# A change to a kernel

A Trainium2 kernel in Tile. Each change is traced through the code before it is run; then its result is given, and at the end why.

## The inputs

From the reference program:

~~~python
D_MODEL = 2048
BATCH = 1
SEQ = 256
DEPTH = 1
LRU_WIDTH = D_MODEL // 2
LRU_HEADS = 8
LRU_BLOCK = LRU_WIDTH // LRU_HEADS
LRU_CONV = 4
LRU_C = 8.0
N_HEADS = 8
N_KV_HEADS = 2
GQA = N_HEADS // N_KV_HEADS
HEAD_DIM = (D_MODEL - LRU_WIDTH) // N_HEADS
ATTN_WIDTH = N_HEADS * HEAD_DIM
KV_WIDTH = N_KV_HEADS * HEAD_DIM
MIX_WIDTH = LRU_WIDTH + ATTN_WIDTH
N_BRANCH = 3
CMP_BLOCK = 32
CMP_STRIDE = 16
SEL_BLOCK = 64
N_SEL = 16
N_LOCAL_SEL = 2
WINDOW = 512
Q_BLOCK = 128
IN_WIDTH = 2 * LRU_WIDTH + ATTN_WIDTH + 6 * KV_WIDTH + N_BRANCH * N_HEADS
D_FF = 3 * D_MODEL
FFN_CONV = 3
EPS = 1e-6
NEG_INF = -1e30
FORCE_SCORE = 1e4
kernel_name = 'hymba_rglru_nsa_convffn_block'
~~~

The reference program's inputs, by name, type and shape:

~~~text
x: float32 [1, 256, 2048]
g_mix: float32 [1, 2048]
w_in: float32 [1, 2048, 4632]
lru_conv_w: float32 [1, 4, 1024]
lru_conv_b: float32 [1, 1024]
lru_wa: float32 [1, 8, 128, 128]
lru_ba: float32 [1, 1024]
lru_wx: float32 [1, 8, 128, 128]
lru_bx: float32 [1, 1024]
lru_lambda: float32 [1, 1024]
cmp_pe_k: float32 [1, 32, 128]
cmp_w1_k: float32 [1, 4096, 128]
cmp_b1_k: float32 [1, 128]
cmp_w2_k: float32 [1, 128, 128]
cmp_pe_v: float32 [1, 32, 128]
cmp_w1_v: float32 [1, 4096, 128]
cmp_b1_v: float32 [1, 128]
cmp_w2_v: float32 [1, 128, 128]
g_lru_out: float32 [1, 1024]
g_attn_out: float32 [1, 1024]
w_out: float32 [1, 2048, 2048]
g_ffn: float32 [1, 2048]
w_up: float32 [1, 2048, 12288]
ffn_conv_w: float32 [1, 3, 6144]
ffn_conv_b: float32 [1, 6144]
w_down: float32 [1, 6144, 2048]
g_final: float32 [2048]
~~~

## The kernel

This version passes the check below.

~~~python
from collections import deque
from contextlib import ExitStack
import concourse.bass as bass
import concourse.tile as tile
from concourse import mybir
from concourse._compat import with_exitstack
from concourse.masks import make_causal_mask, make_identity
F32 = mybir.dt.float32
F32R = mybir.dt.float32r
AF = mybir.ActivationFunctionType
OP = mybir.AluOpType
AX = mybir.AxisListType
P = 128
S = 256
NB = S // P
D = 2048
KT = D // P
LRU = 1024
HEADS = 8
KVH = 2
GQA = HEADS // KVH
FF = 3 * D
NC = 15
CB = 32
CS = 16
EPS = 1e-6
NEG = -1e30
QSCALE = 128 ** -0.5
LOAD = 2048
PART = 1024
LOOK_LOAD = 5
LOOK_SPLIT = 2
FF_CUT = 3
PACE = 655
TAIL = 8
C_X, C_G, C_Q, C_KC, C_VC, C_KS, C_VS, C_KW, C_VW, C_BG = (
    0, 1024, 2048, 3072, 3328, 3584, 3840, 4096, 4352, 4608)
class Part:
    def __init__(self, load, k0, nk, cols, mm, post):
        self.load, self.k0, self.nk, self.cols = load, k0, nk, cols
        self.mm, self.post, self.pre = mm, post, None
        self.hi = self.lo = None
        self.lo_first = False
class Lane:
    def __init__(self):
        self.tasks, self.due = deque(), 0
    def add(self, task):
        self.tasks.append(task)
    def run(self, now):
        while self.tasks and self.due <= now:
            try:
                self.due = max(self.due, now - PACE) + next(self.tasks[0])
            except StopIteration:
                self.tasks.popleft()
    def drain(self):
        for t in self.tasks:
            for _ in t:
                pass
        self.tasks.clear()
@with_exitstack
def hymba_block(ctx, tc, x, g_mix, w_in, lru_conv_w, lru_conv_b, lru_wa, lru_ba, lru_wx, lru_bx, lru_lambda,
                cmp_pe_k, cmp_w1_k, cmp_b1_k, cmp_w2_k, cmp_pe_v, cmp_w1_v, cmp_b1_v, cmp_w2_v,
                g_lru_out, g_attn_out, w_out, g_ffn, w_up, ffn_conv_w, ffn_conv_b, w_down, g_final, out):
    nc = tc.nc
    PSUM = bass.MemoryType.PSUM
    pool = lambda name, bufs=1, **kw: ctx.enter_context(tc.tile_pool(name=name, bufs=bufs, **kw))
    cst = pool("cst")
    resp = pool("res")
    acts = pool("acts", 2 * KT // 4)
    rawp = pool("raw", 3)
    hip = pool("hi", 4)
    lop = pool("lo", 4)
    sm = pool("sm", 2)
    ev = pool("ev", 1)
    ps_mm = pool("ps_mm", 2, space=PSUM)
    ps_s = pool("ps_s", 2, space=PSUM)
    ps_t = pool("ps_t", 2, space=PSUM)
    mm = nc.tensor.matmul
    tt = nc.vector.tensor_tensor
    stt = nc.vector.scalar_tensor_tensor
    ts = nc.vector.tensor_scalar
    act = nc.scalar.activation
    ident = cst.tile([P, P], F32, name="ident")
    make_identity(nc, ident)
    xr = resp.tile([P, NB, D], F32, name="xr")
    x3 = x[0].rearrange("(b p) c -> p b c", p=P)
    def load_x(cg):
        nc.sync.dma_start(xr[:, :, cg * 512:(cg + 1) * 512], x3[:, :, cg * 512:(cg + 1) * 512])
    gm_row = cst.tile([KT, P], F32, name="gm_row")
    load_x(0)
    nc.scalar.dma_start(gm_row, g_mix[0].rearrange("(k p) -> k p", p=P))
    warm = rawp.tile([P, LOAD], F32, name="raw")[:, :256]
    nc.vector.memset(warm, 0.0)
    wps = ps_s.tile([P, 512], F32, name="s")
    for _ in range(4):
        mm(wps[:, :256], lhsT=warm[:, :P], rhs=warm, start=True, stop=True)
    mixctx, cmpctx = ExitStack(), ExitStack()
    mix = mixctx.enter_context(tc.tile_pool(name="mix", bufs=1))
    cmpp = cmpctx.enter_context(tc.tile_pool(name="cmpp", bufs=1))
    rows = cmpp.tile([98, P], F32, name="rows")
    frow = cmpp.tile([96, 2, P], F32, name="frow")
    perow = cmpp.tile([64, P], F32, name="perow")
    r128 = lambda v: v.rearrange("(k p) -> k p", p=P)
    def load_vectors():
        q = nc.gpsimd
        q.dma_start(perow[0:32], cmp_pe_k[0])
        q.dma_start(perow[32:64], cmp_pe_v[0])
        q.dma_start(rows[80:81], cmp_b1_k)
        q.dma_start(rows[81:82], cmp_b1_v)
        q.dma_start(rows[0:32], lru_conv_w[0].rearrange("t (k p) -> (t k) p", p=P))
        for r, v in ((32, lru_conv_b), (40, lru_ba), (48, lru_bx), (56, lru_lambda), (64, g_lru_out), (72, g_attn_out)):
            q.dma_start(rows[r:r + 8], r128(v[0]))
        q.dma_start(rows[82:98], r128(g_ffn[0]))
        q.dma_start(frow[:, 0], ffn_conv_w[0, 0:2].rearrange("t (k p) -> (t k) p", p=P))
        q.dma_start(frow[0:48, 1], r128(ffn_conv_w[0, 2]))
        q.dma_start(frow[48:96, 1], r128(ffn_conv_b[0]))
    load_vectors()
    ones = cst.tile([P, 1], F32, name="ones")
    nc.vector.memset(ones, 1.0)
    cmask = cst.tile([P, P], F32, name="cmask")
    make_causal_mask(nc, cmask, mask_val=NEG)
    cval = cst.tile([P, NB, NC], F32, name="cval")
    cneg = cst.tile([P, NB, NC], F32, name="cneg")
    nc.vector.memset(cval, 1.0)
    for b in range(NB):
        nc.gpsimd.affine_select(cval[:, b], cval[:, b], compare_op=OP.is_ge, fill=0.0, base=b * P - (CB - 1),
                                pattern=[[-CS, NC]], channel_multiplier=1)
    ts(cneg, cval, -1.0, -NEG, op0=OP.add, op1=OP.mult)
    gm = cst.tile([P, KT], F32, name="gm")
    vec = cst.tile([P, 98], F32, name="vec")
    fvec = cst.tile([P, 2, 96], F32, name="fvec")
    pe = cst.tile([P, 64], F32, name="pe")
    cols = lambda dst, src, n: (lambda t: (nc.tensor.transpose(t[:, :n], src, ident[:n, :n]),
                                           nc.vector.tensor_copy(dst, t[:, :n])))(ps_t.tile([P, 512], F32, name="pt"))
    cols(gm, gm_row, KT)
    conv_w = lambda tap, t: vec[:, tap * 8 + t:tap * 8 + t + 1]
    conv_b = lambda t: vec[:, 32 + t:33 + t]
    g_lru = lambda t: vec[:, 64 + t:65 + t]
    g_att = lambda t: vec[:, 72 + t:73 + t]
    g_ff = lambda t: vec[:, 82 + t:83 + t]
    f_w = lambda tap, t: fvec[:, tap // 2, (tap % 2) * 48 + t:(tap % 2) * 48 + t + 1]
    f_b = lambda t: fvec[:, 1, 48 + t:49 + t]
    def inv_sqrt(v, y):
        w = v.shape[-1]
        r = sm.tile([P, w], F32, name="rms_r")
        t = sm.tile([P, w], F32, name="rms_t")
        nc.vector.reciprocal(r, v)
        tc.keep_in_program_order(act(r, r, AF.Sqrt))
        if w == 1:
            stt(t, r, v, r, op0=OP.mult, op1=OP.mult)
        else:
            tt(t, r, r, op=OP.mult)
            tt(t, t, v, op=OP.mult)
        ts(t, t, -0.5, 1.5, op0=OP.mult, op1=OP.add)
        tt(y, r, t, op=OP.mult)
    def inv_rms(total, n, name):
        v = sm.tile(total.shape, F32, name="rms_v")
        y = cst.tile(total.shape, F32, name=name)
        ts(v, total, 1.0 / n, EPS, op0=OP.mult, op1=OP.add)
        inv_sqrt(v, y)
        return y
    def across(rs, name):
        t = ps_t.tile([P, 512], F32, name="pt")
        for b in range(NB):
            mm(t[:, b * P:(b + 1) * P], lhsT=rs[:, b:b + 1].to_broadcast([P, P]), rhs=ident, start=True, stop=True)
        r = cst.tile([P, S], F32, name=name)
        nc.vector.tensor_copy(r, t[:, :S])
        return r
    def over_pair(r):
        return r.unsqueeze(1).to_broadcast([P, 2, S])
    def split_new():
        return acts.tile([P, 4, 2, S], F32R, name="act")
    def scratch_new():
        return split_new().bitcast(F32)
    def two_parts(*jobs):
        for dst, src, gain in jobs:
            act(dst[:, 0], src, AF.Copy, **({} if gain is None else {"scale": gain}))
        for dst, src, gain in jobs:
            hi, lo = dst[:, 0].bitcast(F32), dst[:, 1]
            if gain is None:
                tt(lo, src, hi, op=OP.subtract)
            else:
                stt(lo, src, gain, hi, op0=OP.mult, op1=OP.subtract)
    def transpose_in(cg, g, dst):
        for pair in range(2):
            t = ps_t.tile([P, 512], F32, name="pt")
            for j in range(2):
                c = cg * 512 + (pair * 2 + j) * P
                for b in range(NB):
                    nc.tensor.transpose(t[:, j * S + b * P:j * S + (b + 1) * P], xr[:, b, c:c + P], ident)
            two_parts(*[(dst[:, pair * 2 + j], t[:, j * S:(j + 1) * S], g(cg * 4 + pair * 2 + j)) for j in range(2)])
    junk = cst.tile([P, 512], mybir.dt.bfloat16, name="junk")
    def squares(dst, cg):
        for b in range(NB):
            tc.keep_in_program_order(
                act(junk, xr[:, b, cg * 512:(cg + 1) * 512], AF.Square, accum_out=dst[:, b, cg:cg + 1]))
    parts = []
    lanes = {n: Lane() for n in ("x", "att", "lru", "gate")}
    def group(w, c0, ncols, kts, mm_fn, post, cuts=None, row0=0):
        part_k = PART // ncols
        load_k = LOAD // ncols // part_k * part_k
        cuts = cuts or [min(load_k, kts - k) for k in range(0, kts, load_k)]
        state, mine = {}, []
        for i, n in enumerate(cuts):
            k = sum(cuts[:i])
            src = w[row0 + k * P:row0 + (k + n) * P, c0:c0 + ncols].rearrange("(k p) c -> p k c", p=P)
            ld = {"src": src, "n": n, "cols": ncols, "k0": k, "tile": None, "room": None}
            for j in range(0, n, part_k):
                m = min(part_k, n - j)
                mine.append(Part(ld, k + j, m, ncols, (mm_fn, state, kts), post if k + j + m == kts else None))
        for i, p in enumerate(mine):
            p.lo_first = i > 0 and (len(mine) - 1 - i) % 2 == 0
        parts.extend(mine)
        return mine
    def emit_load(ld):
        size = ld["n"] * ld["cols"]
        room, at = ld["room"] or ({}, 0)
        t = room["t"] if at else rawp.tile([P, LOAD], F32, name="raw")
        room["t"] = t
        ld["tile"] = t[:, at:at + size].rearrange("p (k c) -> p k c", k=ld["n"])
        nc.sync.dma_start(ld["tile"], ld["src"])
    def emit_split(p):
        if p.pre:
            p.pre()
        i = p.k0 - p.load["k0"]
        src = p.load["tile"][:, i:i + p.nk].rearrange("p k c -> p (k c)")
        hi = hip.tile([P, PART], F32R, name="hi")
        lo = lop.tile([P, PART], F32R, name="lo")
        n = p.nk * p.cols
        act(hi[:, :n], src, AF.Copy)
        tt(lo[:, :n], src, hi[:, :n].bitcast(F32), op=OP.subtract)
        p.hi = hi[:, :n].rearrange("p (k c) -> p k c", k=p.nk)
        p.lo = lo[:, :n].rearrange("p (k c) -> p k c", k=p.nk)
    def run_stream():
        il = isp = 0
        now = 0
        for i, p in enumerate(parts):
            while il < len(parts) and il <= i + LOOK_LOAD:
                if parts[il].load["tile"] is None:
                    emit_load(parts[il].load)
                if il in on_load:
                    on_load[il]()
                il += 1
            while isp < len(parts) and isp <= i + (1 if i < 9 else LOOK_SPLIT if i < len(parts) - 9 else 3):
                emit_split(parts[isp])
                isp += 1
            fn, state, kts = p.mm
            for j in range(p.nk):
                fn(p, j, p.k0 + j, state, kts)
                now += PACE * p.cols // 256
                if p.post and j == p.nk - 1:
                    p.post(state)
                for lane in lanes.values():
                    lane.run(now)
    on_load = {}
    def mm_weights_still(src):
        def fn(p, j, k, st, kts):
            if k == 0:
                st["ps"] = ps_mm.tile([P, 2, 512], F32, name="mm")
            tiles = [(i, m) for i in range(p.nk) for m in range(2)]
            order = [(low,) + t for low in ((True, False) if p.lo_first else (False, True)) for t in tiles]
            n = len(order) // p.nk
            for low, i, m in order[j * n:(j + 1) * n]:
                o, kk = st["ps"][:, m], p.k0 + i
                a = src(kk)
                w = (p.lo if low else p.hi)[:, i, m * P:(m + 1) * P]
                if low:
                    mm(o[:, S:], lhsT=w, rhs=a[:, 0], start=False, stop=False)
                else:
                    mm(o, lhsT=w, rhs=a.rearrange("p a s -> p (a s)"), start=kk == 0, stop=kk == kts - 1)
        return fn
    def halves(dst, ps):
        t = ev.tile([P, 2, S], F32, name="ev")
        nc.scalar.copy(t, ps[:, :, S:])
        tt(dst, ps[:, :, :S], t, op=OP.add)
    def scaled_halves(dst, ps, rs):
        halves(dst, ps)
        tt(dst, dst, over_pair(shared[rs]), op=OP.mult)
    def normed(a, rs):
        nc.gpsimd.tensor_tensor(a, a, over_pair(shared[rs]), op=OP.mult)
    def mm_weights_move(src):
        def fn(p, j, k, st, kts):
            if k == 0:
                st["ps"] = ps_mm.tile([P, 2, 512], F32, name="mm")
            for b in range(NB):
                moving(st["ps"][:, b, :p.cols], src(k), b, p, j, k, kts)
        return fn
    def moving(o, a, b, p, j, k, kts, keep=lambda ins: ins):
        h, l = a[:, 0, b * P:(b + 1) * P], a[:, 1, b * P:(b + 1) * P]
        keep(mm(o, lhsT=h, rhs=p.hi[:, j], start=k == 0, stop=False))
        mm(o, lhsT=h, rhs=p.lo[:, j], start=False, stop=False)
        mm(o, lhsT=l, rhs=p.hi[:, j], start=False, stop=k == kts - 1)
    xT = []
    xss = cst.tile([P, NB, 4], F32, name="xss")
    shared = {}
    def ready_x(cg):
        xT.append(split_new())
        transpose_in(cg, lambda k: gm[:, k:k + 1], xT[cg])
    def norm_x():
        for cg in range(4):
            squares(xss, cg)
            yield 2000
        cols(pe, perow, 64)
        cols(vec, rows, 98)
        cols(fvec[:, 0], frow[:, 0], 96)
        cols(fvec[:, 1], frow[:, 1], 96)
        tot = sm.tile([P, NB], F32, name="tot")
        nc.vector.tensor_reduce(tot, xss, axis=AX.X, op=OP.add)
        shared["rs"] = inv_rms(tot, D, "rs")
        yield 3000
        shared["rsb"] = across(shared["rs"], "rsb")
        rsq = cst.tile([P, S], F32, name="rsbq")
        nc.vector.tensor_scalar_mul(rsq, shared["rsb"], QSCALE)
        shared["rsbq"] = rsq
        rsh = cst.tile([P, NB], F32, name="rsh")
        nc.vector.tensor_scalar_mul(rsh, shared["rs"], 0.5)
        shared["rsh"] = rsh
        yield from blocks(0)
        yield from blocks(1)
    tiles_of = lambda src: (lambda k: src[k // 4][:, k % 4])
    still_x, move_x = mm_weights_still(tiles_of(xT)), mm_weights_move(tiles_of(xT))
    kcat = mix.tile([P, KVH, 2, S], F32, name="kcat")
    vnat = [mix.tile([P, NB, 2, 256], F32R, name=f"vnat{i}") for i in range(2)]
    qT = mix.tile([P, HEADS, S], F32, name="qT")
    gates = mix.tile([P, NB, 24], F32, name="gates")
    kcmp = mix.tile([P, KVH * NC], F32, name="kcmp")
    vcmp = [mix.tile([NC, KVH, P], F32R, name=f"vcmp{i}") for i in range(2)]
    kvc = cmpp.tile([P, 2, KVH, S], F32, name="kvc")
    w2 = cmpp.tile([P, 2, P], F32, name="w2")
    kbs = [cmpp.tile([P, CB, 2, KVH * NC], F32R, name=f"kbs{i}") for i in range(2)]
    NST = 4 * KVH * NC
    def post_cmp_in(which):
        def post(st):
            halves(kvc[:, which], st["ps"])
        return post
    def blocks(which):
        tt(kvc[:, which], kvc[:, which], over_pair(shared["rsb"]), op=OP.mult)
        src = kvc[:, which].rearrange("p v (n l) -> p l v n", l=CS)
        yield 700
        kb = cmpp.tile([P, CB, KVH * NC], F32, name="kb")
        dst = kb.rearrange("p l (v n) -> p l v n", v=KVH)
        for half in range(2):
            for v in range(KVH):
                off = pe[:, which * CB + half * CS:which * CB + (half + 1) * CS]
                tt(dst[:, half * CS:(half + 1) * CS, v], src[:, :, v, half:half + NC],
                   off.unsqueeze(2).to_broadcast([P, CS, NC]), op=OP.add)
        yield 700
        act(kbs[which][:, :, 0], kb, AF.Copy)
        tt(kbs[which][:, :, 1], kb, kbs[which][:, :, 0].bitcast(F32), op=OP.subtract)
        yield 700
    def mm_cmp(which):
        def fn(p, j, k, st, kts):
            if k % 2:
                return
            if k == 0:
                st["ps"] = ps_s.tile([P, 512], F32, name="s")
            o = st["ps"][:NST, :2 * P]
            w = kbs[which][:, k:k + 2].rearrange("p l a n -> p (l a n)")
            for m, src in enumerate((p.hi, p.lo)):
                mm(o, lhsT=w, rhs=src[:, j:j + 2].rearrange("p k c -> p (k c)"), start=k == 0 and m == 0,
                   stop=k == kts - 2 and m == 1)
        return fn
    def post_cmp(which):
        n = KVH * NC
        def post(st):
            lanes["x"].add(finish_cmp(st["ps"]))
        def finish_cmp(ps):
            ho = cmpp.tile([NST, 2 * P], F32, name="ho")
            nc.vector.tensor_copy(ho, ps[:NST, :2 * P])
            yield 2000
            t = ps_t.tile([P, 512], F32, name="pt")
            nc.tensor.transpose(t[:, :NST], ho[:, P:], ident[:NST, :NST])
            nc.tensor.transpose(t[:, :NST // 2], ho[:NST // 2, :P], ident[:NST // 2, :NST // 2])
            h = cmpp.tile([P, n], F32, name="h")
            nc.vector.tensor_reduce(h, t[:, :NST].rearrange("p (a n) -> p n a", a=4), axis=AX.X, op=OP.add)
            hT = cmpp.tile([P, n], F32, name="hT")
            act(hT, h, AF.Gelu_apprx_tanh, bias=vec[:, 80 + which:81 + which])
            yield 4000
            t = ps_t.tile([P, 512], F32, name="pt")
            if which == 0:
                mm(t[:, :n], lhsT=w2[:, 0], rhs=hT, start=True, stop=True)
                nc.vector.tensor_copy(kcmp, t[:, :n])
            else:
                for v in range(KVH):
                    o = t[:NC, v * P:(v + 1) * P]
                    mm(o, lhsT=hT[:, v * NC:(v + 1) * NC], rhs=w2[:, 1], start=True, stop=True)
                src = t[:NC, :KVH * P].rearrange("p (v d) -> p v d", v=KVH)
                act(vcmp[0], src, AF.Copy)
                tt(vcmp[1], src, vcmp[0].bitcast(F32), op=OP.subtract)
                cmpctx.close()
                open_mixers()
        return post
    def post_keys(br):
        def post(st):
            scaled_halves(kcat[:, :, br], st["ps"], "rsb")
        return post
    ready = set()
    def post_values(br):
        def post(st):
            ready.add(br)
            for b in range(NB):
                act(vnat[0][:, b, br], st["ps"][:, b, :256], AF.Copy, scale=shared["rs"][:, b:b + 1])
            if br == 1:
                for b in range(NB):
                    act(gates[:, b], st["ps"][:, b, 256:280], AF.Tanh, scale=shared["rsh"][:, b:b + 1])
            for b in range(NB):
                stt(vnat[1][:, b, br], st["ps"][:, b, :256], shared["rs"][:, b:b + 1], vnat[0][:, b, br].bitcast(F32),
                    op0=OP.mult, op1=OP.subtract)
            if br == 1:
                ts(gates, gates, 0.5, 0.5, op0=OP.mult, op1=OP.add)
        return post
    def post_q(i):
        def post(st):
            scaled_halves(qT[:, 2 * i:2 * i + 2], st["ps"], "rsbq")
            if i % 2 == 1:
                yA.append(split_new())
                for b in range(NB):
                    lanes["att"].add(attention(i // 2, b))
        return post
    yA, yL = [], []
    att_sq = cst.tile([P, S], F32, name="att_sq")
    late = {}
    def open_mixers():
        late["at"] = mixctx.enter_context(tc.tile_pool(name="at", bufs=1))
        late["lr"] = mixctx.enter_context(tc.tile_pool(name="lr", bufs=1))
        lam = vec[:, 56:64]
        t = [sm.tile([P, 8], F32, name=f"sp{i}") for i in range(4)]
        sp = cst.tile([P, 8], F32, name="sp")
        stt(t[0], lam, -1.0, lam, op0=OP.mult, op1=OP.max)
        act(t[0], t[0], AF.Exp, scale=-1.0)
        ts(t[1], t[0], 2.0, None, op0=OP.add)
        nc.vector.reciprocal(t[1], t[1])
        tt(t[1], t[0], t[1], op=OP.mult)
        tt(t[2], t[1], t[1], op=OP.mult)
        ts(t[3], t[2], 1.0 / 17, None, op0=OP.mult)
        for n in (15, 13, 11, 9, 7, 5, 3):
            stt(t[3], t[3], 1.0 / n, t[2], op0=OP.add, op1=OP.mult)
        stt(t[3], t[3], 1.0, t[1], op0=OP.add, op1=OP.mult)
        ts(t[0], lam, -1.0, 0.0, op0=OP.mult, op1=OP.max)
        stt(sp, t[3], 2.0, t[0], op0=OP.mult, op1=OP.add)
        late["sp2"] = cst.tile([P, 8], F32, name="sp2")
        late["sp4n"] = cst.tile([P, 8], F32, name="sp4n")
        late["vh"] = cst.tile([P, 16], F32, name="vh")
        nc.vector.tensor_scalar_mul(late["sp2"], sp, 2.0)
        nc.vector.tensor_scalar_mul(late["sp4n"], sp, -4.0)
        nc.vector.tensor_scalar_mul(late["vh"], vec[:, 40:56], 0.5)
    def attention(g, b):
        while "at" not in late:
            yield PACE
        at = late["at"]
        nk = b + 1
        qs = slice(b * P, (b + 1) * P)
        nm = sm.tile([P, GQA, 2], F32, name="nm")
        tot = sm.tile([P, GQA, 3], F32, name="at_tot")
        cf = sm.tile([P, GQA, 3], F32, name="cf")
        c = ps_s.tile([P, 512], F32, name="s")
        c4 = c[:, :GQA * 16].rearrange("p (h n) -> p h n", h=GQA)[:, :, :NC]
        for h in range(GQA):
            mm(c4[:, h], lhsT=qT[:, g * GQA + h, qs], rhs=kcmp[:, g * NC:(g + 1) * NC], start=True, stop=True)
        pc = at.tile([P, GQA, NC], F32, name="pc")
        cm = sm.tile([P, GQA], F32, name="cm")
        tt(pc, c4, cneg[:, b].unsqueeze(1).to_broadcast([P, GQA, NC]), op=OP.add)
        nc.vector.tensor_reduce(cm, pc, axis=AX.X, op=OP.max)
        tt(pc, pc, cm.unsqueeze(2).to_broadcast([P, GQA, NC]), op=OP.subtract)
        act(pc, pc, AF.Exp)
        nc.vector.tensor_reduce(tot[:, :, 0], pc, axis=AX.X, op=OP.add)
        tt(pc, pc, cval[:, b].unsqueeze(1).to_broadcast([P, GQA, NC]), op=OP.mult)
        yield 700
        w = nk * P
        hpb = 2 // nk
        pr = at.tile([P, GQA, 2, S], F32, name="pr")
        for h0 in range(0, GQA, hpb):
            s = ps_s.tile([P, 512], F32, name="s")
            s4 = s.rearrange("p (h r k) -> p h r k", h=hpb, r=2)
            for i in range(hpb):
                mm(s4[:, i], lhsT=qT[:, g * GQA + h0 + i, qs], rhs=kcat[:, g, :, :w], start=True, stop=True)
            diag = s4[:, :, :, w - P:].rearrange("p h r k -> p (h r) k")
            tt(diag, diag, cmask.unsqueeze(1).to_broadcast([P, hpb * 2, P]), op=OP.add)
            nc.vector.tensor_reduce(nm[:, h0:h0 + hpb], s4, axis=AX.X, op=OP.max, negate=True)
            for i in range(hpb):
                for r in range(2):
                    act(pr[:, h0 + i, r, :w], s4[:, i, r], AF.Exp, bias=nm[:, h0 + i, r:r + 1],
                        accum_out=tot[:, h0 + i, r + 1:r + 2])
            yield 1400
        yield 1000
        nc.vector.reciprocal(cf, tot)
        tt(cf, cf, gates[:, b, g * GQA * 3:(g + 1) * GQA * 3].rearrange("p (h r) -> p h r", r=3), op=OP.mult)
        tt(pc, pc, cf[:, :, 0:1].to_broadcast([P, GQA, NC]), op=OP.mult)
        for r in range(2):
            for h in range(GQA):
                (nc.gpsimd.tensor_scalar if r else ts)(pr[:, h, r, :w], pr[:, h, r, :w], cf[:, h, r + 1:r + 2], None, op0=OP.mult)
            yield 1500
        while len(ready) < 2:
            yield PACE
        o = ps_s.tile([P, 512], F32, name="s")
        steps = [(r, k) for r in range(2) for k in range(nk)] + [None]
        before = None
        def weigh(job, first, last):
            kp, p, v = job
            mm(o, lhsT=v[0], rhs=p[0][:kp], start=first, stop=False)
            mm(o, lhsT=v[0], rhs=p[1][:kp], start=False, stop=False)
            mm(o, lhsT=v[1], rhs=p[0][:kp], start=False, stop=last)
        for n, step in enumerate(steps):
            t = ps_t.tile([P, 512], F32, name="pt")
            kp = P if step else NC
            for h in range(GQA):
                src = pr[:, h, step[0], step[1] * P:(step[1] + 1) * P] if step else pc[:, h]
                nc.tensor.transpose(t[:kp, h * P:(h + 1) * P], src, ident)
            pT = [at.tile([P, 512], F32R, name=f"pT{n % 2}{i}") for i in range(2)]
            act(pT[0][:kp], t[:kp], AF.Copy)
            tt(pT[1][:kp], t[:kp], pT[0][:kp].bitcast(F32), op=OP.subtract)
            if before:
                weigh(before, n == 1, False)
            before = kp, pT, [v[:, step[1], step[0], g * P:(g + 1) * P] if step else c[:, g] for v, c in zip(vnat, vcmp)]
            yield 2000
        weigh(before, False, True)
        yield 900
        sq = at.tile([P, 512], F32R, name="pT00").bitcast(F32)
        act(sq, o, AF.Square)
        two_parts(*[(yA[g][:, h, :, qs], o[:, h * P:(h + 1) * P], g_att(g * GQA + h)) for h in range(GQA)])
        nc.gpsimd.tensor_tensor(sq[:, :256], sq[:, :256], sq[:, 256:], op=OP.add)
        nc.gpsimd.tensor_tensor(sq[:, :P], sq[:, :P], sq[:, P:256], op=OP.add)
        if g == 0:
            nc.gpsimd.tensor_copy(att_sq[:, qs], sq[:, :P])
        else:
            nc.gpsimd.tensor_tensor(att_sq[:, qs], att_sq[:, qs], sq[:, :P], op=OP.add)
        yield 1500
        if g == 1 and b == NB - 1:
            yield 5000
            shared["rsA"] = channel_rms(att_sq, "rsA")
    def channel_rms(sq, name):
        t = ps_t.tile([P, 512], F32, name="pt")
        for b in range(NB):
            mm(t[:, b:b + 1], lhsT=sq[:, b * P:(b + 1) * P], rhs=ones, start=True, stop=True)
        tot = sm.tile([P, NB], F32, name="tot")
        nc.vector.tensor_copy(tot, t[:, :NB])
        return inv_rms(tot, LRU, name)
    lru_sq = cst.tile([P, S], F32, name="lru_sq")
    gated = []
    halfway = []
    def post_lru_x(i):
        def post(st):
            xp = late["lr"].tile([P, 2, S + 3], F32, name="xp")
            nc.gpsimd.memset(xp[:, :, 0:3], 0.0)
            scaled_halves(xp[:, :, 3:], st["ps"], "rsb")
            lanes["lru"].add(lru(i, xp))
            if i == 3:
                lanes["lru"].add(recurrence())
        return post
    def lru(i, xp):
        lr = late["lr"]
        if i % 2 == 0:
            halfway.append(scratch_new())
        mine = halfway[i // 2][:, (i % 2) * 2:(i % 2) * 2 + 2]
        q, iu = mine[:, :, 0], mine[:, :, 1]
        u = lr.tile([P, 2, S], F32, name="u")
        u2 = [lr.tile([P, 2, S], F32R, name=f"u{n}") for n in range(2)]
        e = xp[:, :, 3:]
        r = q
        wg2 = [lr.tile([P, 2, 2, P], F32R, name=f"wg{n}") for n in range(2)]
        wg = q.rearrange("p j (h e) -> p j h e", h=2)
        nc.gpsimd.dma_start(wg[:, 0], lru_wa[0, 2 * i:2 * i + 2].rearrange("h p e -> p h e"))
        nc.gpsimd.dma_start(wg[:, 1], lru_wx[0, 2 * i:2 * i + 2].rearrange("h p e -> p h e"))
        act(wg2[0], wg, AF.Copy)
        tt(wg2[1], wg, wg2[0].bitcast(F32), op=OP.subtract)
        for m in range(2):
            t = 2 * i + m
            act(u[:, m], xp[:, m, 0:S], AF.Identity, scale=conv_w(0, t), bias=conv_b(t))
            for tap in range(1, 4):
                stt(u[:, m], xp[:, m, tap:tap + S], conv_w(tap, t), u[:, m], op0=OP.mult, op1=OP.add)
            act(u2[0][:, m], u[:, m], AF.Copy)
            tt(u2[1][:, m], u[:, m], u2[0][:, m].bitcast(F32), op=OP.subtract)
            yield 1500
        yield 700
        for m in range(2):
            t = 2 * i + m
            gp = ps_t.tile([P, 512], F32, name="pt")
            for j in range(2):
                o = gp[:, j * S:(j + 1) * S]
                mm(o, lhsT=wg2[0][:, j, m], rhs=u2[0][:, m], start=True, stop=False)
                mm(o, lhsT=wg2[0][:, j, m], rhs=u2[1][:, m], start=False, stop=False)
                mm(o, lhsT=wg2[1][:, j, m], rhs=u2[0][:, m], start=False, stop=True)
            act(r[:, m], gp[:, :S], AF.Tanh, scale=0.5, bias=late["vh"][:, t:t + 1])
            act(iu[:, m], gp[:, S:], AF.Tanh, scale=0.5, bias=late["vh"][:, 8 + t:9 + t])
            act(e[:, m], r[:, m], AF.Exp, scale=late["sp4n"][:, t:t + 1], bias=late["sp4n"][:, t:t + 1])
            act(r[:, m], r[:, m], AF.Tanh, scale=late["sp2"][:, t:t + 1], bias=late["sp2"][:, t:t + 1])
            yield 1300
        stt(q, e, 1.0, r, op0=OP.add, op1=OP.mult)
        stt(iu, iu, 1.0, u, op0=OP.add, op1=OP.mult)
        yield 1300
    def post_lru_g(i):
        def post(st):
            gt = late["lr"].tile([P, 2, S], F32, name=f"gt{i}")
            scaled_halves(gt, st["ps"], "rsb")
            gated.append(gt)
            if i == 3:
                for n in range(4):
                    lanes["lru"].add(gate(n, gated[n]))
        return post
    def recurrence():
        lr = late["lr"]
        room = [lr.tile([P, 2, S], F32, name="u")]
        room += [lr.tile([P, 2, S], F32R, name=f"u{n}").bitcast(F32) for n in range(2)]
        room.append(lr.tile([P, 2, 2, P], F32R, name="wg0").bitcast(F32).rearrange("p a b e -> p a (b e)"))
        mine = [halfway[i // 2][:, (i % 2) * 2:(i % 2) * 2 + 2] for i in range(4)]
        for m, w in zip(room, mine):
            stt(m, w[:, :, 0], 2.0, w[:, :, 0], op0=OP.subtract, op1=OP.mult)
            act(w[:, :, 0], w[:, :, 0], AF.Identity, scale=-1.0, bias=1.0)
            yield 700
        for m in room:
            act(m, m, AF.Sqrt, scale=-0.25)
        yield 2000
        for m, w in zip(room, mine):
            tt(w[:, :, 1], w[:, :, 1], m, op=OP.mult)
            for j in range(2):
                nc.vector.tensor_tensor_scan(m[:, j], w[:, j, 0], w[:, j, 1], 0.0, op0=OP.mult, op1=OP.add)
            late.setdefault("h", []).append(m)
            yield 1500
    def gate(i, gt):
        act(gt, gt, AF.Gelu_apprx_tanh)
        yield 700
        tt(gt, gt, late["h"][i], op=OP.mult)
        if i % 2 == 0:
            yL.append(split_new())
        two_parts(*[(yL[i // 2][:, (i % 2) * 2 + m], gt[:, m], g_lru(2 * i + m)) for m in range(2)])
        yield 700
        act(gt, gt, AF.Square)
        if i == 0:
            nc.gpsimd.tensor_tensor(lru_sq, gt[:, 0], gt[:, 1], op=OP.add)
        else:
            for m in range(2):
                nc.gpsimd.tensor_tensor(lru_sq, lru_sq, gt[:, m], op=OP.add)
        yield 700
        if i == 3:
            yield 4000
            shared["rsL"] = channel_rms(lru_sq, "rsL")
    hT = []
    hss = cst.tile([P, NB, 4], F32, name="hss")
    def post_out(kind, cg):
        def post(st):
            if cg == 0 and kind == 1:
                for lane in lanes.values():
                    lane.drain()
                mixctx.close()
            sl = slice(cg * 512, (cg + 1) * 512)
            for b in range(NB):
                stt(xr[:, b, sl], st["ps"][:, b], shared["rsL" if kind else "rsA"][:, b:b + 1], xr[:, b, sl], op0=OP.mult, op1=OP.add)
            if kind == 1:
                hT.append(split_new())
                transpose_in(cg, g_ff, hT[cg])
                squares(hss, cg)
                if cg == 3:
                    tot = sm.tile([P, NB], F32, name="tot")
                    nc.vector.tensor_reduce(tot, hss, axis=AX.X, op=OP.add)
                    shared["rsb2"] = across(inv_rms(tot, D, "rs2"), "rsb2")
                    late["ff"] = ctx.enter_context(tc.tile_pool(name="ff", bufs=2))
                    late["gf"] = pool("tail").tile([P, D], F32, name="gf")
                    nc.gpsimd.dma_start(late["gf"], bass.AP(tensor=g_final.tensor, offset=g_final.offset, ap=[[0, P], [1, D]]))
        return post
    FT = FF // P // FF_CUT
    aT = []
    fss = cst.tile([P, NB, 4], F32, name="fss")
    def post_up_u(t0):
        def post(st):
            ff = late["ff"]
            up = ff.tile([P, 2, S + 2], F32, name="up")
            cv = ff.tile([P, 2, S], F32, name="cv")
            nc.gpsimd.memset(up[:, :, 0:2], 0.0)
            halves(up[:, :, 2:], st["ps"])
            normed(up[:, :, 2:], "rsb2")
            for m in range(2):
                t = t0 + m
                ts(cv[:, m], up[:, m, 0:S], f_w(0, t), None, op0=OP.mult)
                stt(cv[:, m], up[:, m, 1:1 + S], f_w(1, t), cv[:, m], op0=OP.mult, op1=OP.add)
                stt(cv[:, m], up[:, m, 2:2 + S], f_w(2, t), cv[:, m], op0=OP.mult, op1=OP.add)
                act(cv[:, m], cv[:, m], AF.Gelu_apprx_tanh, bias=f_b(t))
            normed(cv, "rsb2")
            late["cv"] = cv
        return post
    def post_up_v(t0):
        def post(st):
            cv = late["cv"]
            i = t0 % FT
            if i % 4 == 0:
                aT.append(split_new())
            v = late["ff"].tile([P, 2, S], F32, name="v")
            halves(v, st["ps"])
            tt(v, v, cv, op=OP.mult)
            two_parts((aT[t0 // 4][:, i % 4:i % 4 + 2].rearrange("p k a s -> p a k s"), v, None))
        return post
    def post_down(piece, cg):
        sl = slice(cg * 512, (cg + 1) * 512)
        def post(st):
            tt(xr[:, :, sl], st["ps"], xr[:, :, sl], op=OP.add)
            if piece == FF_CUT - 1:
                squares(fss, cg)
                for b in range(NB):
                    nc.gpsimd.tensor_tensor(xr[:, b, sl], xr[:, b, sl], late["gf"][:, sl], op=OP.mult)
                if cg == 2:
                    nc.vector.tensor_reduce(fpre, fss[:, :, :3], axis=AX.X, op=OP.add)
                    ts(fpre, fpre, 1.0 / D, EPS, op0=OP.mult, op1=OP.add)
                    act(junk[:, 0:1], ones, AF.Sqrt)
        return post
    fpre = cst.tile([P, NB], F32, name="fpre")
    def mm_tail(p, j, k, st, kts):
        if k == 0:
            st["ps"] = [ps_s.tile([P, 512], F32, name="s") for _ in range(NB)]
            st["rest"] = []
        rest = k >= kts - TAIL
        def one(b, p, j, k):
            moving(st["ps"][b], last_act(k), b, p, j, k, kts, tc.keep_in_program_order)
        one(0, p, j, k)
        if rest:
            st["rest"].append((p, j, k))
        else:
            one(1, p, j, k)
        if k == kts - 1:
            finish(0, st)
            for q in st["rest"]:
                one(1, *q)
            finish(1, st)
    def finish(b, st):
        sl = slice(3 * 512, 4 * 512)
        h = xr[:, b, sl]
        v = sm.tile([P, 1], F32, name="fin_v")
        rs = sm.tile([P, 1], F32, name="fin_rs")
        tt(h, st["ps"][b], h, op=OP.add)
        act(junk, h, AF.Square, accum_out=fss[:, b, 3:4])
        ts(v, fss[:, b, 3:4], 1.0 / D, fpre[:, b:b + 1], op0=OP.mult, op1=OP.add)
        inv_sqrt(v, rs)
        o3 = out[0].rearrange("(b p) c -> p b c", p=P)
        act(xr[:, b, 0:512], xr[:, b, 0:512], AF.Copy, scale=rs)
        nc.vector.tensor_scalar_mul(xr[:, b, 512:1024], xr[:, b, 512:1024], rs)
        nc.sync.dma_start(o3[:, b, 0:1024], xr[:, b, 0:1024])
        act(xr[:, b, 1024:1536], xr[:, b, 1024:1536], AF.Copy, scale=rs)
        stt(h, h, rs, late["gf"][:, sl], op0=OP.mult, op1=OP.mult)
        nc.scalar.dma_start(o3[:, b, 1024:], xr[:, b, 1024:])
    wi, wo, wu, wd = w_in[0], w_out[0], w_up[0], w_down[0]
    def by_turns(a, b):
        n = len(parts) - len(a) - len(b)
        parts[n:] = [p for pair in zip(a, b) for p in pair]
        for p, q in zip(parts[n::2], parts[n + 1::2]):
            room = {}
            p.load["room"], q.load["room"] = (room, 0), (room, p.nk * p.cols)
    halves_of = [4] * (KT // 4)
    gk = group(wi, C_KC, 256, KT, still_x, post_cmp_in(0), cuts=[2, 2, 4, 4, 4])
    gv = group(wi, C_VC, 256, KT, still_x, post_cmp_in(1), cuts=halves_of)
    by_turns(gk[1:], gv)
    for cg in range(4):
        gk[cg + (cg > 0)].pre = lambda cg=cg: ready_x(cg)
    group(wi, C_KS, 256, KT, still_x, post_keys(0))
    with_cmp = lambda g, w, which: by_turns(g, group(w[0], 0, P, CB, mm_cmp(which), post_cmp(which), cuts=[8] * (CB // 8)))
    with_cmp(group(wi, C_KW, 256, KT, still_x, post_keys(1), cuts=halves_of), cmp_w1_k, 0)
    still_q = lambda i, cuts=None: group(wi, C_Q + i * 256, 256, KT, still_x, post_q(i), cuts=cuts)
    with_cmp(still_q(0, halves_of), cmp_w1_v, 1)
    group(wi, C_VW, 280, KT, move_x, post_values(1))
    still_q(1)
    group(wi, C_VS, 256, KT, move_x, post_values(0))
    still_q(2)
    still_q(3)
    for i in range(4):
        group(wi, C_X + i * 256, 256, KT, still_x, post_lru_x(i))
        group(wi, C_G + i * 256, 256, KT, still_x, post_lru_g(i))
    for kind, src, row0 in ((0, yA, LRU), (1, yL, 0)):
        for cg in range(4):
            group(wo, cg * 512, 512, LRU // P, mm_weights_move(tiles_of(src)), post_out(kind, cg), row0=row0)
    still_h = mm_weights_still(tiles_of(hT))
    for piece in range(FF_CUT):
        for t0 in range(piece * FT, (piece + 1) * FT, 2):
            group(wu, t0 * P, 256, KT, still_h, post_up_u(t0))
            group(wu, FF + t0 * P, 256, KT, still_h, post_up_v(t0))
        last_act = lambda k, base=piece * FT // 4: aT[base + k // 4][:, k % 4]
        for cg in range(4):
            end = piece == FF_CUT - 1 and cg == 3
            group(wd, cg * 512, 512, FT, mm_tail if end else mm_weights_move(last_act),
                  None if end else post_down(piece, cg), row0=piece * FT * P)
    for cg in range(1, 4):
        on_load[2 * cg] = lambda cg=cg: load_x(cg)
    on_load[0] = lambda: lanes["x"].add(norm_x())
    lanes["x"].due = 6 * 4 * PACE
    w2_load = lambda: [nc.gpsimd.dma_start(w2[:, i], w[0]) for i, w in enumerate((cmp_w2_k, cmp_w2_v))]
    on_load[9] = w2_load
    run_stream()
_INS = ['x', 'g_mix', 'w_in', 'lru_conv_w', 'lru_conv_b', 'lru_wa', 'lru_ba', 'lru_wx', 'lru_bx', 'lru_lambda',
        'cmp_pe_k', 'cmp_w1_k', 'cmp_b1_k', 'cmp_w2_k', 'cmp_pe_v', 'cmp_w1_v', 'cmp_b1_v', 'cmp_w2_v',
        'g_lru_out', 'g_attn_out', 'w_out', 'g_ffn', 'w_up', 'ffn_conv_w', 'ffn_conv_b', 'w_down', 'g_final']
_OUTS = [((1, S, D), 'float32')]
def kernel(**inputs):
    import numpy as _np
    import concourse.bacc as _bacc
    from concourse.bass_utils import run_bass_kernel_spmd as _run
    nc = _bacc.Bacc("TRN2", target_bir_lowering=False, num_devices=1)
    arrays, args = {}, []
    for name in _INS:
        a = _np.ascontiguousarray(inputs[name])
        arrays[f"in_{name}_dram"] = a
        args.append(nc.dram_tensor(f"in_{name}_dram", a.shape, mybir.dt.from_np(a.dtype), kind="ExternalInput").ap())
    for i, (shape, dtype) in enumerate(_OUTS):
        args.append(nc.dram_tensor(f"out_{i}_dram", shape, mybir.dt.from_np(_np.dtype(dtype)), kind="ExternalOutput").ap())
    with tile.TileContext(nc, schedule_with_timeline_sim=True) as tc:
        hymba_block(tc, *args)
    r = _run(nc, [arrays], core_ids=[0])
    return r.results[0]["out_0_dram"]
~~~

## The check

Each version is built for the chip and then run in the instruction-level simulator with its race detector on. The run must end, and the outputs must be finite and agree with the reference within bounds. A version can fail by a data race, a semaphore race, a deadlock, NaN or inf, wrong values, a read of memory that it has not written, or a refusal by the build. The simulator fills memory that was never written with NaN and refuses most reads of bytes that still belong to an earlier tile. Tile gives a tile its slot at its first write; tiles of one tag take their slots in the order in which the code first writes them, while other ready work may be reordered; a deadlock over slots is found when the kernel is built. The race detector takes semaphore waits and drains, with what follows from them, as order. Queue order serves between TensorE's matmuls and transposes, except in the row-tile case below; on another engine it does not order a compute instruction's write after an earlier compute instruction's read, whatever the distance. It also counts as data races, when nothing orders them, two engines on one PSUM bank and 32-partition quadrant, reads included; two matmuls from different row tiles of one tiling mode into one bank and quadrant; and two Pool instructions in which different Q7 cores both read or both write the same 16 partitions, the cores being counted from each operand's start partition. A wait on an engine's compute instruction covers its earlier compute instructions. Most reads of SBUF or PSUM bytes last written under another tensor's name are refused, padding included.

## Change 1, to the kernel above

~~~diff
--- before.py
+++ after.py
@@ -96,6 +96,7 @@
         mm(wps[:, :256], lhsT=warm[:, :P], rhs=warm, start=True, stop=True)
     mixctx, cmpctx = ExitStack(), ExitStack()
     mix = mixctx.enter_context(tc.tile_pool(name="mix", bufs=1))
+    lr = mixctx.enter_context(tc.tile_pool(name="lr", bufs=1))
     cmpp = cmpctx.enter_context(tc.tile_pool(name="cmpp", bufs=1))
     rows = cmpp.tile([98, P], F32, name="rows")
     frow = cmpp.tile([96, 2, P], F32, name="frow")
@@ -195,7 +196,7 @@
             tc.keep_in_program_order(
                 act(junk, xr[:, b, cg * 512:(cg + 1) * 512], AF.Square, accum_out=dst[:, b, cg:cg + 1]))
     parts = []
-    lanes = {n: Lane() for n in ("x", "att", "lru", "gate")}
+    lanes = {n: Lane() for n in ("x", "q", "att", "lru", "gate")}
     def group(w, c0, ncols, kts, mm_fn, post, cuts=None, row0=0):
         part_k = PART // ncols
         load_k = LOAD // ncols // part_k * part_k
@@ -309,13 +310,14 @@
         shared["rs"] = inv_rms(tot, D, "rs")
         yield 3000
         shared["rsb"] = across(shared["rs"], "rsb")
-        rsq = cst.tile([P, S], F32, name="rsbq")
-        nc.vector.tensor_scalar_mul(rsq, shared["rsb"], QSCALE)
-        shared["rsbq"] = rsq
         rsh = cst.tile([P, NB], F32, name="rsh")
         nc.vector.tensor_scalar_mul(rsh, shared["rs"], 0.5)
         shared["rsh"] = rsh
+        rsqt = cst.tile([P, NB], F32, name="rsqt")
+        nc.vector.tensor_scalar_mul(rsqt, shared["rs"], QSCALE)
+        shared["rsq"] = rsqt
         yield from blocks(0)
+        decay_scales()
         yield from blocks(1)
     tiles_of = lambda src: (lambda k: src[k // 4][:, k % 4])
     still_x, move_x = mm_weights_still(tiles_of(xT)), mm_weights_move(tiles_of(xT))
@@ -327,7 +329,7 @@
     vcmp = [mix.tile([NC, KVH, P], F32R, name=f"vcmp{i}") for i in range(2)]
     kvc = cmpp.tile([P, 2, KVH, S], F32, name="kvc")
     w2 = cmpp.tile([P, 2, P], F32, name="w2")
-    kbs = [cmpp.tile([P, CB, 2, KVH * NC], F32R, name=f"kbs{i}") for i in range(2)]
+    kbs = []
     NST = 4 * KVH * NC
     def post_cmp_in(which):
         def post(st):
@@ -345,6 +347,8 @@
                 tt(dst[:, half * CS:(half + 1) * CS, v], src[:, :, v, half:half + NC],
                    off.unsqueeze(2).to_broadcast([P, CS, NC]), op=OP.add)
         yield 700
+        kbs.append(split_new().rearrange("p k a s -> p (k a s)")[:, :CB * 2 * KVH * NC]
+                   .rearrange("p (l a n) -> p l a n", l=CB, a=2))
         act(kbs[which][:, :, 0], kb, AF.Copy)
         tt(kbs[which][:, :, 1], kb, kbs[which][:, :, 0].bitcast(F32), op=OP.subtract)
         yield 700
@@ -388,12 +392,24 @@
                 act(vcmp[0], src, AF.Copy)
                 tt(vcmp[1], src, vcmp[0].bitcast(F32), op=OP.subtract)
                 cmpctx.close()
-                open_mixers()
+                late["at"] = mixctx.enter_context(tc.tile_pool(name="at", bufs=1))
         return post
     def post_keys(br):
         def post(st):
             scaled_halves(kcat[:, :, br], st["ps"], "rsb")
         return post
+    def by_token(st, rs):
+        tok = lr.tile([P, NB, 512], F32, name="tok")
+        for b in range(NB):
+            act(tok[:, b], st["ps"][:, b], AF.Copy, scale=shared[rs][:, b:b + 1])
+        return tok
+    def turned(tok, pair):
+        t = ps_t.tile([P, 512], F32, name="pt")
+        for j in range(2):
+            c = (pair * 2 + j) * P
+            for b in range(NB):
+                nc.tensor.transpose(t[:, j * S + b * P:j * S + (b + 1) * P], tok[:, b, c:c + P], ident)
+        return t.rearrange("p (j s) -> p j s", j=2)
     ready = set()
     def post_values(br):
         def post(st):
@@ -409,20 +425,22 @@
             if br == 1:
                 ts(gates, gates, 0.5, 0.5, op0=OP.mult, op1=OP.add)
         return post
-    def post_q(i):
-        def post(st):
-            scaled_halves(qT[:, 2 * i:2 * i + 2], st["ps"], "rsbq")
-            if i % 2 == 1:
-                yA.append(split_new())
-                for b in range(NB):
-                    lanes["att"].add(attention(i // 2, b))
-        return post
+    def post_q(g):
+        def post(st):
+            lanes["q"].add(queries(g, by_token(st, "rsq")))
+        return post
+    def queries(g, tok):
+        for pair in range(2):
+            yield 1300
+            h = g * GQA + pair * 2
+            act(qT[:, h:h + 2], turned(tok, pair), AF.Copy)
+        yA.append(split_new())
+        for b in range(NB):
+            lanes["att"].add(attention(g, b))
     yA, yL = [], []
     att_sq = cst.tile([P, S], F32, name="att_sq")
     late = {}
-    def open_mixers():
-        late["at"] = mixctx.enter_context(tc.tile_pool(name="at", bufs=1))
-        late["lr"] = mixctx.enter_context(tc.tile_pool(name="lr", bufs=1))
+    def decay_scales():
         lam = vec[:, 56:64]
         t = [sm.tile([P, 8], F32, name=f"sp{i}") for i in range(4)]
         sp = cst.tile([P, 8], F32, name="sp")
@@ -483,6 +501,8 @@
                         accum_out=tot[:, h0 + i, r + 1:r + 2])
             yield 1400
         yield 1000
+        while 1 not in ready:
+            yield PACE
         nc.vector.reciprocal(cf, tot)
         tt(cf, cf, gates[:, b, g * GQA * 3:(g + 1) * GQA * 3].rearrange("p (h r) -> p h r", r=3), op=OP.mult)
         tt(pc, pc, cf[:, :, 0:1].to_broadcast([P, GQA, NC]), op=OP.mult)
@@ -536,19 +556,23 @@
         nc.vector.tensor_copy(tot, t[:, :NB])
         return inv_rms(tot, LRU, name)
     lru_sq = cst.tile([P, S], F32, name="lru_sq")
-    gated = []
+    scanned = []
     halfway = []
-    def post_lru_x(i):
-        def post(st):
-            xp = late["lr"].tile([P, 2, S + 3], F32, name="xp")
-            nc.gpsimd.memset(xp[:, :, 0:3], 0.0)
-            scaled_halves(xp[:, :, 3:], st["ps"], "rsb")
-            lanes["lru"].add(lru(i, xp))
-            if i == 3:
+    def post_lru_x(cg):
+        def post(st):
+            tok = by_token(st, "rs")
+            for pair in range(2):
+                lanes["lru"].add(lru(2 * cg + pair, tok, pair))
+            if cg == 1:
                 lanes["lru"].add(recurrence())
         return post
-    def lru(i, xp):
-        lr = late["lr"]
+    def lru(i, tok, pair):
+        while "vh" not in late:
+            yield PACE
+        yield 1300
+        xp = lr.tile([P, 2, S + 3], F32, name="xp")
+        nc.gpsimd.memset(xp[:, :, 0:3], 0.0)
+        act(xp[:, :, 3:], turned(tok, pair), AF.Copy)
         if i % 2 == 0:
             halfway.append(scratch_new())
         mine = halfway[i // 2][:, (i % 2) * 2:(i % 2) * 2 + 2]
@@ -588,17 +612,11 @@
         stt(q, e, 1.0, r, op0=OP.add, op1=OP.mult)
         stt(iu, iu, 1.0, u, op0=OP.add, op1=OP.mult)
         yield 1300
-    def post_lru_g(i):
-        def post(st):
-            gt = late["lr"].tile([P, 2, S], F32, name=f"gt{i}")
-            scaled_halves(gt, st["ps"], "rsb")
-            gated.append(gt)
-            if i == 3:
-                for n in range(4):
-                    lanes["lru"].add(gate(n, gated[n]))
+    def post_lru_g(cg):
+        def post(st):
+            lanes["gate"].add(gate(cg, by_token(st, "rs")))
         return post
     def recurrence():
-        lr = late["lr"]
         room = [lr.tile([P, 2, S], F32, name="u")]
         room += [lr.tile([P, 2, S], F32R, name=f"u{n}").bitcast(F32) for n in range(2)]
         room.append(lr.tile([P, 2, 2, P], F32R, name="wg0").bitcast(F32).rearrange("p a b e -> p a (b e)"))
@@ -614,38 +632,46 @@
             tt(w[:, :, 1], w[:, :, 1], m, op=OP.mult)
             for j in range(2):
                 nc.vector.tensor_tensor_scan(m[:, j], w[:, j, 0], w[:, j, 1], 0.0, op0=OP.mult, op1=OP.add)
-            late.setdefault("h", []).append(m)
+            scanned.append(m)
             yield 1500
-    def gate(i, gt):
-        act(gt, gt, AF.Gelu_apprx_tanh)
+    def gate(cg, tok):
+        while len(scanned) < 4:
+            yield PACE
+        yield 1300
+        turns = [turned(tok, pair) for pair in range(2)]
+        gts = [lr.tile([P, 2, S], F32, name=f"gt{pair}") for pair in range(2)]
+        for gt, t in zip(gts, turns):
+            act(gt, t, AF.Gelu_apprx_tanh)
         yield 700
-        tt(gt, gt, late["h"][i], op=OP.mult)
-        if i % 2 == 0:
-            yL.append(split_new())
-        two_parts(*[(yL[i // 2][:, (i % 2) * 2 + m], gt[:, m], g_lru(2 * i + m)) for m in range(2)])
-        yield 700
-        act(gt, gt, AF.Square)
-        if i == 0:
-            nc.gpsimd.tensor_tensor(lru_sq, gt[:, 0], gt[:, 1], op=OP.add)
-        else:
-            for m in range(2):
-                nc.gpsimd.tensor_tensor(lru_sq, lru_sq, gt[:, m], op=OP.add)
-        yield 700
-        if i == 3:
-            yield 4000
+        yL.append(split_new())
+        for pair, gt in enumerate(gts):
+            i = 2 * cg + pair
+            tt(gt, gt, scanned[i], op=OP.mult)
+            two_parts(*[(yL[cg][:, pair * 2 + m], gt[:, m], g_lru(2 * i + m)) for m in range(2)])
+            yield 700
+        for pair, gt in enumerate(gts):
+            act(gt, gt, AF.Square)
+            if cg == 0 and pair == 0:
+                nc.gpsimd.tensor_tensor(lru_sq, gt[:, 0], gt[:, 1], op=OP.add)
+            else:
+                for m in range(2):
+                    nc.gpsimd.tensor_tensor(lru_sq, lru_sq, gt[:, m], op=OP.add)
+            yield 700
+        if cg == 1:
+            yield 1300
             shared["rsL"] = channel_rms(lru_sq, "rsL")
     hT = []
     hss = cst.tile([P, NB, 4], F32, name="hss")
     def post_out(kind, cg):
         def post(st):
-            if cg == 0 and kind == 1:
+            if cg == 0 and kind == 0:
                 for lane in lanes.values():
                     lane.drain()
                 mixctx.close()
             sl = slice(cg * 512, (cg + 1) * 512)
             for b in range(NB):
                 stt(xr[:, b, sl], st["ps"][:, b], shared["rsL" if kind else "rsA"][:, b:b + 1], xr[:, b, sl], op0=OP.mult, op1=OP.add)
-            if kind == 1:
+            if kind == 0:
                 hT.append(split_new())
                 transpose_in(cg, g_ff, hT[cg])
                 squares(hss, cg)
@@ -748,20 +774,19 @@
     by_turns(gk[1:], gv)
     for cg in range(4):
         gk[cg + (cg > 0)].pre = lambda cg=cg: ready_x(cg)
-    group(wi, C_KS, 256, KT, still_x, post_keys(0))
     with_cmp = lambda g, w, which: by_turns(g, group(w[0], 0, P, CB, mm_cmp(which), post_cmp(which), cuts=[8] * (CB // 8)))
-    with_cmp(group(wi, C_KW, 256, KT, still_x, post_keys(1), cuts=halves_of), cmp_w1_k, 0)
-    still_q = lambda i, cuts=None: group(wi, C_Q + i * 256, 256, KT, still_x, post_q(i), cuts=cuts)
-    with_cmp(still_q(0, halves_of), cmp_w1_v, 1)
+    wide = lambda c0, post: group(wi, c0, 512, KT, move_x, post)
+    for cg in range(2):
+        wide(C_X + cg * 512, post_lru_x(cg))
+    with_cmp(group(wi, C_KS, 256, KT, still_x, post_keys(0), cuts=halves_of), cmp_w1_k, 0)
+    with_cmp(group(wi, C_KW, 256, KT, still_x, post_keys(1), cuts=halves_of), cmp_w1_v, 1)
+    wide(C_Q, post_q(0))
     group(wi, C_VW, 280, KT, move_x, post_values(1))
-    still_q(1)
     group(wi, C_VS, 256, KT, move_x, post_values(0))
-    still_q(2)
-    still_q(3)
-    for i in range(4):
-        group(wi, C_X + i * 256, 256, KT, still_x, post_lru_x(i))
-        group(wi, C_G + i * 256, 256, KT, still_x, post_lru_g(i))
-    for kind, src, row0 in ((0, yA, LRU), (1, yL, 0)):
+    wide(C_Q + 512, post_q(1))
+    for cg in range(2):
+        wide(C_G + cg * 512, post_lru_g(cg))
+    for kind, src, row0 in ((1, yL, 0), (0, yA, LRU)):
         for cg in range(4):
             group(wo, cg * 512, 512, LRU // P, mm_weights_move(tiles_of(src)), post_out(kind, cg), row0=row0)
     still_h = mm_weights_still(tiles_of(hT))
~~~

### Trace

1. Hunks in order.
 - Pool `lr` opens next to `mix`, before `cmpp`.
 - Lane "q" is added.
 - `rsbq` goes; `rsqt` [P,2] comes; `decay_scales()` is called between `blocks(0)` and `blocks(1)`.
 - `kbs` moves from `cmpp` to tag "act".
 - `at` opens where `open_mixers()` was.
 - `by_token` (tag "tok", one slot, 4096 B) and `turned` (tag "pt", one bank) are new.
 - `post_q`/`queries`, `lru`, `gate` and `post_lru_x`/`post_lru_g` take 512-column groups.
 - Attention waits on `1 not in ready` before reading `gates`.
 - `post_out` swaps kinds for the drain and for `hT`.
 - Group order becomes X0, X1, KS+cmp_k, KW+cmp_v, Q0, VW, VS, Q1, G0, G1, wo on `yL`, wo on `yA`.

2. Space, since `lr` and `cmpp` now coexist.
 - Outer pools: cst about 8928, xr 16384, acts 65536, raw 24576, hi and lo 32768, sm about 1100, ev 2048. Sum about 151340.
 - mix: kcat 4096, vnat 8192, qT 8192, gates 192, kcmp 128, vcmp 2048 = 22848.
 - lr: tok 4096, xp 2080, u/u0/u1 6144, wg0/wg1 4096, gt0/gt1 4096 = 20512. The old lr had gt0..gt3 and no tok, also 20512.
 - cmpp without kbs: rows 512, frow 1024, perow 512, kvc 4096, w2 1024, kb 3840, ho 1024, h and hT 256 = 12288.
 - With cmpp the total is about 206988. With `at` (256+8192+8192 = 16640) it is about 211340, against about 208 KiB = 212992. The old `at` phase held the same pools plus rsbq (1024) less rsqt (32), 992 B more. It fits. Stack order also holds: mix, lr, cmpp; cmpp closes, then `at` opens on top.

3. Lane x times (`now`). gk and gv take 32 steps of 655, ending at 20960. `norm_x` starts at 15720. The squares run at 15720, 18340, 20305 and 22270; 512-column steps are 1310. At 24890 come the four `cols` and `rs`, at 27510 `rsb`, `rsh`, `rsqt` and the first `kvc` product. kb follows at 28820, kbs[0] at 30130, and `decay_scales` with `vh` at 31440. kbs[1] comes near 34060. `decay_scales` reads `vec`, written at 24890 by `cols(vec, rows, 98)`. X0 ends at 41920, so `shared["rs"]` and `vh` exist when `by_token` and `lru` need them.

4. Can the single "tok" slot be claimed while an old read is still unemitted? X0's tok is written at 41920. lru(0) turns it at 43230. Its remaining yields end near 51090, where lru(1) begins, and lru(1) turns at 52400. X1's `by_token` writes at 62880, later in the code. lru(3) reads X1's tok near 73000; Q0's post is near 125700. Q1's readers come 1310 and 2620 after its post, and G0's post comes 20960 after. G0's tok is turned one step after its post, since `scanned` filled long before, and G1's tok is 20960 later. No cycle over "tok".

5. Tag "act", eight slots of 8 KiB. xT takes four, kbs[0] and kbs[1] two, halfway[0] and halfway[1] the last two. kbs is released after the cmp matmuls (about 83800 and 104800), before yA[0] is first written in attention(0,0). halfway is released by the last scan of `recurrence`, which `gate` requires through `while len(scanned) < 4`. So yA and yL need four slots and four are free while xT lives. hT takes the xT slots after G1's last matmul. aT takes those of yL and yA. The order is satisfiable.

6. kbs view: 32*2*30 = 1920 of 2048 elements. `kbs[which][:, k:k+2]` has strides 60, 30, 1 and merges into 120 columns = NST. All 1920 elements are written by the Copy and the subtract. kbs[0] precedes kbs[1] in the append order, and cmp_k starts only after 62880. The operands remain F32R.

7. `yL` right after G1: is it emitted before its matmuls? Let T be G1's post. gate(1) yields 1300, due T+645. After k=0 (T+1310) come the turns and Gelu, due T+1355. After k=1 (T+2620), `yL.append` and pair 0, due T+2665. After k=2 (T+3930), pair 1. k=4 reads yL[1][:,0] and k=6 reads [:,2]; both are emitted. yL[0] was filled during G1's 20960.

8. `rsL`: continuing, the pair 0 square is after k=3, and the pair 1 square after k=4 with due T+6595. After k=5 (T+7860) comes `yield 1300`, due max(6595, 7205)+1300 = T+8505. After k=6 (T+9170), `channel_rms` sets `shared["rsL"]`. The post at k=7 reads it before the lanes run. It closes one step ahead of the read.

9. `yA` before kind 0: from Q0's end, VW takes about 11456, VS 10480, Q1 20960, G0 and G1 41920, and four yL groups 41920, about 127000. Attention(0,0) passes `len(ready) < 2` near 22000. With yields rounded up to steps (2000 counting as 2620), g=0 ends near 58000 and g=1 near 103000. All yA writes precede the reads. `rsA` follows after 5000, and the drain at kind 0, cg 0 would supply it anyway. That drain goes x, q, att, lru, gate, so `queries` feeds att first and `recurrence` precedes gate.

10. `at` opens near 111000, ahead of attention. `while 1 not in ready` ends at VW's post, which also emits `gates`; no deadlock, because VW's parts do not depend on the lane.

11. Index check. `turned` takes columns (2*pair+j)*128 of a 512 group; lru(2*cg+pair) uses t = 2i+m, the same channel. yL[cg][:, pair*2+m] goes with g_lru(2i+m). Heads g*4+2*pair+j match qT. Token scaling on partitions before the transpose equals the old `rsb` scaling, and QSCALE is in `rsqt`. lru_sq is first written at cg 0, pair 0, then accumulated for the other three pairs.

12. Legality and banks. `by_token` is ScalarE from PSUM to SBUF with a [P,1] scale. `turned` fills one pt bank by TensorE transposes, and the readers are ScalarE. The gate holds both pt slots but consumes them with no yield between. The Trainium skill's PSUM page calls two engines on one bank and quadrant an error; the Gelu reads depend on the transposes through the tile, so they are ordered. GpSimd touches only SBUF. ps_s serves mm_cmp before attention starts.

13. `lr` single slots: u, u0, u1 and wg0 become `scanned` and nothing reallocates them. gt0/gt1 are reused by gate(1) after gate(0) in the same lane. `mixctx.close()` still happens in the second wo family, after the drain, ahead of `ff` opening at kind 0, cg 3.

14. Weighing: no fault was found. The riskiest new access is `shared["rsL"]` in `post_out(1, 0)`, closed by the shortened `yield 1300`, which puts `channel_rms` after k=6. The next is the space, closed by the removal of `rsbq` and of kbs from `cmpp`. The forecast is a pass.

Verdict before the run: it passes the check (chance of passing: 85 in 100).

### Result

The version passed the check.

## Why change 1 passed

A near version read memory that it had not written, or went out of bounds:

~~~text
RuntimeError: Attempt to read data for sbuf tensor gates_157 (id: 27) accessed memory that's uninitialized
~~~

From that version to this one:

~~~diff
--- before.py
+++ after.py
@@ -502,4 +502,6 @@
             yield 1400
         yield 1000
+        while 1 not in ready:
+            yield PACE
         nc.vector.reciprocal(cf, tot)
         tt(cf, cf, gates[:, b, g * GQA * 3:(g + 1) * GQA * 3].rearrange("p (h r) -> p h r", r=3), op=OP.mult)
~~~

Starting attention from the first query group, which stands before VW, is what could have broken this version. `queries(0)` now adds attention(0,0) before `post_values(1)` has written `gates`. In the kernel before the change, `post_q` added attention only when `i % 2 == 1`. That was after `still_q(1)`, which followed VW, so `gates` was always written first.

Count from Q0's post, T. VW has 280 columns, so a step costs 655*280//256 = 716. The second `turned` and `lanes["att"].add(attention(g, b))` come at T+2148. Attention(0,0) resumes at T+2864, T+4296 and T+5728, then reaches the `gates` read at T+6444. VW's post comes at T+11456. Without a wait, the read is emitted 5012 before the code that writes `gates`.

The near version lacks exactly `while 1 not in ready:` and `yield PACE`. Its message says that `gates_157` "accessed memory that's uninitialized", and the only read of that tile in attention is the `tt(cf, cf, gates[...])` just below.

`post_values` does `ready.add(br)` first, but the lane resumes only after the whole post has returned, so the `gates` writes precede the read in the code. The later `while len(ready) < 2` stands after the read and cannot protect it. The deciding rule is in the code and the message: for most reads, as for this `tt`, a tile must be written in code before it is read.

On a chip. No chip run of this version is shown, and a pass in the simulator leaves that open.

The trace in hindsight. Step 10 decided it. It names `while 1 not in ready`, says it ends at VW's post "which also emits `gates`", and finds no deadlock. It does not work out that the read would otherwise fall at T+6444 against a post at T+11456, and step 14 ranks `rsL` and space above it.

One attribution is false. Step 14 says the space is "closed by the removal of `rsbq` and of kbs from `cmpp`". With `rsbq` kept beside `rsqt`, the `at` phase would be 212364 B by the trace's count, still under about 208 KiB. Moving `kbs` is what matters: 206988 + 15360 = 222348 B would not fit.

The recount agrees with steps 7 and 8. The pass settles the doubts about space, the "tok" and "act" slots, and `rsL` for this build.

To carry over. When a change reorders weight groups and starts a lane coroutine earlier, compute for each shared tile it reads when the writing post runs, and where that post would come after the first read, check that a wait on it stands above the first read, not only above a later one.
